# A change to a kernel

A Trainium2 kernel in raw Bass. Each change is traced through the code before it is run; then its result is given, and at the end why.

## The inputs

From the reference program:

~~~python
D_MODEL = 1024
BATCH = 1
SEQ = 256
DEPTH = 2
CTX_LEN = 256
GRID_W = 64
Q_BLOCK = 128
ROPE_THETA = 10000.0
EPS = 1e-6
F_GROUPS = 4
F_GROUP_DIM = 128
F_WIDTH = F_GROUPS * F_GROUP_DIM
MLA_HEADS = 8
MLA_Q_RANK = 256
MLA_KV_RANK = 256
MLA_NOPE_DIM = 64
MLA_ROPE_DIM = 32
MLA_QK_DIM = MLA_NOPE_DIM + MLA_ROPE_DIM
MLA_V_DIM = 64
MLA_WIDTH = MLA_HEADS * MLA_V_DIM
GQA_HEADS = 8
GQA_KV_HEADS = 2
GQA_GROUP = GQA_HEADS // GQA_KV_HEADS
GQA_HEAD_DIM = 64
GQA_WIDTH = GQA_HEADS * GQA_HEAD_DIM
GQA_KV_WIDTH = GQA_KV_HEADS * GQA_HEAD_DIM
N_BRANCHES = 3
D_FF = 4 * D_MODEL
N_MOD = 6
KV_COLS = MLA_KV_RANK + MLA_ROPE_DIM + 2 * GQA_KV_WIDTH
KV_SPLITS = (MLA_KV_RANK, MLA_KV_RANK + MLA_ROPE_DIM, MLA_KV_RANK + MLA_ROPE_DIM + GQA_KV_WIDTH)
REST_SPLITS = (F_WIDTH, F_WIDTH + MLA_Q_RANK, F_WIDTH + MLA_Q_RANK + GQA_WIDTH)
IN_COLS = KV_COLS + F_WIDTH + MLA_Q_RANK + GQA_WIDTH + N_BRANCHES * D_MODEL
D_FF_2 = 2816
NSA_HEADS = 8
NSA_GROUPS = 2
NSA_DH = 64
def setup_inputs(seed=0):
    out = dict(first_inputs(seed))
    for name, value in second_inputs(seed + 1).items():
        if name != "x":
            out[name + "_2"] = value
    return out
def setup_inputs(seed=0):
    import zlib
    import numpy as np
    out = dict(_drawn_inputs(seed))
    spreads = {}
    factors = {'ctx': 6.179,
     'b_ada': 4.541,
     'b_gate': 8.0,
     'mla_q_g': 8.0,
     'mla_kv_g': 8.0,
     'w_uq': 5.197,
     'w_uk': 5.846,
     'gqa_q_g': 8.0,
     'gqa_k_g': 8.0,
     'cmp_pos_k_2': 4.296,
     'gla_a_b_2': 2.969}
    for name, (base, spread) in spreads.items():
        noise = np.random.default_rng([zlib.crc32(name.encode()), seed]).standard_normal(out[name].shape)
        drawn = base * np.exp(spread * noise) if base else spread * noise
        out[name] = __import__('jax').numpy.asarray(drawn.astype(out[name].dtype))
    for name, factor in factors.items():
        out[name] = (out[name] * factor).astype(out[name].dtype)
    return out
~~~

## The kernel

This version passes the check below. Parts that the changes do not touch are left out, as marked.

~~~python
from contextlib import ExitStack, contextmanager
import concourse.bass as bass
from concourse import mybir
F32 = mybir.dt.float32
F32R = mybir.dt.float32r
ALU = mybir.AluOpType
ACT = mybir.ActivationFunctionType
AX = mybir.AxisListType.X
P = 128
D = 1024
KD = D // P
CTX, SEQ = 256, 256
TOK = CTX + SEQ
# ... lines 14 to 17 left out
MODS = 6 * D // P
# ... lines 19 to 21 left out
FF1 = 4 * D
# ... lines 23 to 48 left out
for _t, _names in enumerate(VEC_TILES):
# ... lines 50 to 64 left out
def shape_constants():
# ... lines 66 to 89 left out
    rows = np.repeat(np.arange(SEQ // grid_w), grid_w).astype(np.float32)
# ... lines 91 to 107 left out
    for strip in range(2):
        for row, col, v in ((0, 0, -1), (1, 3, 1), (2, 4, 2), (3, 5, 2)):
            stat[32 * strip + row, col] = v / D
        for row, col in ((0, 6), (2, 7)):
            stat[64 + 32 * strip + row, col] = 1 / D
# ... lines 113 to 129 left out
    return {"consts": consts, "minus_ones": -np.ones((1, D), np.float32), "bucket_of_distance": toeplitz,
# ... lines 131 to 150 left out
    def take(self):
        b = self.bank
        self.bank = (b + 1) % BANKS
        return b, self.next(f"bank{b}")
# ... lines 155 to 178 left out
        tiles = per.pop("tiles", 0)
# ... lines 180 to 184 left out
        before = dict(self.count)
# ... lines 186 to 193 left out
class Chip:
    def __init__(self, nc, ctx):
        def sb(name, n, dtype=F32):
            return ctx.enter_context(nc.sbuf_tensor(name, [P, n], dtype))
        def both(name, n):
            with nc.sbuf_tensor(name, [P, n], F32) as plain:
                pass
            return plain, sb(f"{name}_r", n, F32R)
        def sem(name):
            return ctx.enter_context(nc.semaphore(name))
        self.ring, self.ring_lo = zip(*(both(f"ring{s}", SLOT) for s in range(SLOTS)))
        self.ring_hi = [sb(f"ring{s}_hi", SLOT, F32R) for s in range(SLOTS)]
        self.xT = sb("xT", KD * TOK)[:, :].rearrange("p (k t) -> p k t", k=KD)
        hbuf, hbuf_r = both("hT", 2 * KD * TOK)
        def halves(n):
            return tuple(hbuf_r[:, j * KD * n:(j + 1) * KD * n].rearrange("p (k t) -> p k t", k=KD) for j in range(2))
        self.h, self.h2 = halves(TOK), halves(SEQ)
        self.squares = hbuf[:, 0:KD * TOK].rearrange("p (k t) -> p k t", k=KD)
        self.tokens = hbuf[:, 0:4 * D].rearrange("p (t d) -> p t d", t=4)
        self.token_squares = hbuf[:, 4 * D:8 * D].rearrange("p (t d) -> p t d", t=4)
        self.beside_h = hbuf[:, KD * TOK:KD * TOK + NORM_SCRATCH]
        self.token_rows = hbuf[0:3, 2 * KD * TOK - D - TOK:2 * KD * TOK - D]
        self.feature_rows = hbuf[0:3, 2 * KD * TOK - D:2 * KD * TOK]
        at = 2 * KD * SEQ
        self.bias = hbuf[:, at:at + 2 * P * HEADS].rearrange("p (h u) -> p h u", h=HEADS)
        at += 2 * P * HEADS
        blocks = JP * 32
        self.kbuf = [hbuf[:, at + x * blocks:at + (x + 1) * blocks].rearrange("p (j n) -> p j n", j=JP) for x in range(2)]
# ... lines 222 to 234 left out
        self.ps = ctx.enter_context(nc.psum_tensor("ps", [P, BANKS, 512], F32))
# ... lines 236 to 240 left out
        self.bank_done = [sem(f"bank_done{b}") for b in range(BANKS)]
        self.bank_read = [sem(f"bank_read{b}") for b in range(BANKS)]
# ... lines 243 to 255 left out
    def area(self, at, *dims, rounded=False):
        n = 1
        for d in dims:
            n *= d
        v = (self.arena_r if rounded else self.arena)[:, at:at + n]
        if len(dims) == 1:
            return v
        names = "abcd"[:len(dims)]
        return v.rearrange(f"p ({' '.join(names)}) -> p {' '.join(names)}", **dict(zip(names[1:], dims[1:])))
    def split(self, hi, lo, *dims):
        return self.area(hi, *dims, rounded=True), self.area(lo, *dims, rounded=True)
    def moved(self, result):
        return self.bank_read[result[0]], result[1]
# ... lines 269 to 272 left out
        t, r, _ = VEC[name]
# ... lines 274 to 293 left out
SQ, MEAN, STD, PLAIN = 0, 4096, 4608, 5120
HID, HID_HI, HID_SLOTS = 0, 4 * KD * TOK, 4
A2, A2_HI, SILU2, PLAIN2, SQ2, STD2 = 0, 5632, 11264, 12288, 16400, 18448
(QA, KSLC, KWIN, VSLC, VWIN, GA, KCMP, VCMP, HIDK, ALR, PCT, OA, PROB2, PROBT2, QB, KB, KIN, Z, T1, VB,
 RB, OB, DCH) = (0, 1024, 1280, 1536, 1792, 2048, 2112, 2128, 2256, 2320, 2576, 3088, 4112, 5648,
                 7184, 8208, 9232, 10256, 11280, 12304, 14352, 16400, 18704)
STATE, SQO, TAIL = PROB2, KB, OB
CAUSAL = DCH + 16
GATE1, OA_HI, OB_HI, MIXED2, MIXED2_HI = QA, GA, STATE + 1024, VB, RB
ENDS, SCRATCH_Y, NORM_SCRATCH = QN, 12288, 1024
# ... lines 304 to 310 stand in the diff
N_VEC = len(VEC)
FIRST_VEC = [name for name, _ in VEC_TILES[0]]
NARROW = {35: 16, 50: 3 * HEADS}
WHOLE = (38, 41, 44, 47)
HALVED = (39, 40, 42, 43, 45, 46, 48, 49, 51, 52)
HALVES_2 = {f"half{slot}": sum(j % SLOTS == slot for j in HALVED) for slot in range(SLOTS)}
SPLITS = {f"split{slot}": PANELS_2 // SLOTS - sum(j % SLOTS == slot for j in WHOLE) for slot in range(SLOTS)}
# ... lines 318 to 330 left out
def dft_steps(l):
    todo = [(half, g) for half in ((0, 1) if l == 0 else (1,)) for g in range(4)]
    return {3 + j: u for j, u in enumerate(todo)}
def pv_opens(u, todo):
    return LAG <= u < len(todo) + LAG and todo[u - LAG][3] == 0
def build(nc, W, out, scratch, copies):
    with ExitStack() as ctx:
        k = Chip(nc, ctx)
        S, ps, area = k.sem, k.ps, k.area
# ... lines 340 to 361 left out
        plain = area(PLAIN, KD, TOK)
# ... lines 363 to 405 left out
        def _(sp):
# ... lines 407 to 412 left out
            def load(s, parts):
                for j, (dst, src) in enumerate(parts):
# ... lines 415 to 422 left out
            def ada(l, c0):
# ... lines 424 to 435 left out
            def project_second():
                s, _, _ = T.panel()
                sp.wait_ge(k.bank_done[THIRD_TAKE % BANKS], THIRD_TAKE // BANKS + 1)
                small_keys(s, 0)
            sp.dma_start(k.const[:, 0:EARLY], W["consts"][:, 0:EARLY]).then_inc(S["const_in"], 16)
            xn, vn = area(XN, 4, D), area(VN, 3, P)
# ... lines 442 to 452 left out
            for j in first[0:SLOTS]:
                ada(0, j * 256)
            for j in first[SLOTS:ADA_FIRST - 2]:
                ada(0, j * 256)
# ... lines 457 to 474 left out
            for j in first[ADA_FIRST - 2:]:
                ada(0, j * 256)
# ... lines 477 to 482 left out
            def modulations(first, n):
                for j in range(first, first + n):
                    ada(j // (MODS // 2), j % (MODS // 2) * 256)
# ... lines 486 to 525 left out
            def mix_and_mlp(l):
# ... lines 527 to 529 left out
                def gates(g, n):
                    for j in range(2):
                        s = slot()
                        c0 = GATE0 + g * D + n + j * 256
# ... lines 534 to 557 left out
                if l == 0:
                    with sp.Fori(0, 4) as i, T.loop(i, 4, {"panel": 4}):
                        for j in range(4):
                            s = slot()
                            load(s, [(at(s, 0, 2, D), rows(W["w2"][lay])[:, bass.ds(i * 8 + 2 * j, 2), :])])
                else:
                    sp.wait_ge(S["row_copied"], 16)
                    for j in range(2 * KD):
                        s = slot()
                        load(s, [(at(s, 0, 2, D), rows(W["w2"][lay])[:, 2 * j:2 * j + 2, :])])
# ... lines 568 to 572 left out
            def ffn(l, f):
# ... lines 574 to 583 left out
                for j in range(FT // 2):
                    s = slot()
                    load(s, [(at(s, 0, 2, D), down[:, 2 * j:2 * j + 2, :])])
            def second_mixer(l):
# ... lines 588 to 633 left out
                cols(4392 + D, 768)
# ... lines 635 to 639 left out
                cols(4392 + D + 768, 256)
# ... lines 641 to 654 left out
            for t, rows_ready in enumerate(("first_rows", "last_rows")):
                sp.wait_ge(S[rows_ready], 2)
                sp.dma_start(out[0, t * P:t * P + P, :], area(0, 2, D)[:, t, :]).then_inc(S["out_done"], 16)
            sp.wait_ge(S["out_done"], 32)
        @block.tensor
        def _(pe):
# ... lines 661 to 674 left out
            def products(o, pairs, start=True, stop=True):
# ... lines 676 to 678 left out
                for j, (lhsT, rhs) in enumerate(passes):
# ... lines 680 to 685 left out
            def abreast(outs, pairs, start=True, stop=True):
# ... lines 687 to 689 left out
                for j in range(n):
                    for t, o in enumerate(outs):
# ... lines 692 to 710 left out
            def flip(o, src):
                return pe.transpose(o, src, ident)
# ... lines 713 to 720 left out
            for kt in range(KD):
                b = bank()
                for t in range(4):
                    mm = flip(ps[:, b, t * P:t * P + P], area(XN, 4, D)[:, t, kt * P:kt * P + P])
                mm.then_inc(k.bank_done[b], 1)
            def modulation():
                b = bank()
                for j in range(2):
                    s, rounds, _ = T.whole_panel()
                    pe.wait_ge(k.panel_landed[s], rounds * LAND)
                    fresh[0] = True
                    w = k.ring[s][:, :].rearrange("p (k n) -> p k n", k=KD)
                    for kt in range(KD):
                        strip = slice(32 * (kt % 4), 32 * (kt % 4) + 32)
                        mm = products(ps[strip, b, j * 256:j * 256 + 256], [(k.silu_c[:, 2 * kt:2 * kt + 32], w[:, kt, :])], kt < 4, kt >= 4)
                mm.then_inc(k.bank_done[b], 1)
                return T.last()
            def mods_turned(row, group):
                pe.wait_ge(*k.moved(row))
                b = bank()
                for t in range(4):
                    mm = products(ps[:, b, 2 * t:2 * t + 2], [(k.mod_rows[group % 2][:, t * P:t * P + P], k.col("sel")[:, 0:2])])
                mm.then_inc(k.bank_done[b], 1)
            def first_norm():
                pe.wait_ge(*k.moved(conditions))
                modulate()
                modulate()
# ... lines 748 to 760 stand in the diff
                    r = VEC_ROWS[t]
                    mm = pe.transpose(ps[:, b, t * P:t * P + r], area(VN, 3, P)[0:r, t, :], ident[0:r, 0:r])
                mm.then_inc(k.bank_done[b], 1)
            def awake(b, n):
                for _ in range(n):
                    pe.matmul(ps[:, b, 0:256], ident, k.const[:, 0:256], start=True, stop=True, skip_group_check=True)
            def shift(tiles, cols):
                b = bank()
                for kt, residual in enumerate(tiles):
# ... lines 770 to 777 left out
            def weighted(b, kts, cols, gains, mean):
                for kt in kts:
# ... lines 780 to 788 left out
            def coefficients(cols, sums, scratch, tiles):
# ... lines 790 to 800 left out
                for t in range(nt):
                    mm = flip(ps[0:nr, b, t * P:t * P + P], scratch.coef[:, t, 0:nr])
                mm.then_inc(k.bank_done[b], 1)
                turned = T.last()
# ... lines 805 to 815 left out
                pe.wait_ge(*k.moved(turned))
# ... lines 817 to 819 left out
                for t in range(nt):
                    mm = flip(ps[0:33, b, t * P:t * P + P], scratch.ends[:, t, :])
# ... lines 822 to 851 left out
            ada = {"rows": None, "group": 0}
            def modulate():
                before, ada["rows"] = ada["rows"], modulation()
                if before:
                    mods_turned(before, ada["group"] - 1)
                ada["group"] += 1
            def modulated_last():
                mods_turned(ada["rows"], ada["group"] - 1)
                ada["rows"] = None
            def project(l, cols, behind=None):
# ... lines 862 to 868 left out
                else:
# ... lines 870 to 875 left out
                    def early(kts, passes, start=False):
                        for kt in kts:
                            if passes[0][0] == 0:
                                pe.wait_ge(S["h_ready"], T.next("h_ready"))
                            for i, j in passes:
                                for m, b in enumerate(bs):
# ... lines 882 to 884 left out
                    modulate()
                    pe.wait_ge(k.lo_ready[s], T.split_rounds(s))
                    early(range(2), ((1, 0),))
                    modulated_last()
# ... lines 889 to 913 left out
                for t in range(4):
                    mm = flip(ps[:, b, t * P:t * P + P], vgT[:, t * P:t * P + P])
# ... lines 916 to 961 left out
            def attention(l, cols):
# ... lines 963 to 965 left out
                turned = {}
# ... lines 967 to 971 left out
                for u in range(len(todo) + LAG):
                    if LAG <= u < len(todo) + LAG:
                        _, half, _, _ = todo[u - LAG]
                        pe.wait_ge(S["prob_ready"], T.next("prob_ready"))
                        for a in range(2):
                            b = bank()
                            for t in range(HALVES[half][1] // P):
                                mm = flip(ps[:, b, t * P:t * P + P], prob[:, (u - LAG) % 2, a, t * P:t * P + P])
                            mm.then_inc(k.bank_done[b], 1)
                        turned[u - LAG] = T.last()
# ... lines 982 to 999 left out
                    if u in GROUPS[l]:
                        modulate()
                    if u == LAST[l]:
                        modulated_last()
# ... lines 1004 to 1028 left out
                    if u >= LAG:
# ... lines 1030 to 1033 left out
                        pe.wait_ge(*k.moved(turned[u - LAG]))
# ... lines 1035 to 1082 left out
            def mlp(l, cols, behind):
# ... lines 1084 to 1095 left out
                for kt in range(4 * KD - HID_SLOTS):
                    if kt % 2 == 0:
                        w = view(panel(), 0, 2, D)
# ... lines 1099 to 1111 left out
                for m in range(KD):
                    for j in range(2):
                        if m == 0:
                            w = view(panel(), 0, 2, D)
# ... lines 1116 to 1187 left out
            def ffn():
# ... lines 1189 to 1192 left out
                for kt in range(FT):
                    if kt % 2 == 0:
                        w = view(panel(), 0, 2, D)
# ... lines 1196 to 1202 left out
                for m, b in enumerate(bs):
# ... lines 1204 to 1228 left out
            def in_projections():
# ... lines 1230 to 1240 left out
                for t in range(2):
                    mm = flip(ps[:, b, t * P:t * P + P], rstd2[:, t * P:t * P + P])
# ... lines 1243 to 1265 left out
                turned = T.last()
# ... lines 1267 to 1281 left out
                pe.wait_ge(*k.moved(turned))
# ... lines 1283 to 1297 left out
            def sparse_attention(compressed, keys_in):
# ... lines 1299 to 1307 left out
                pv, turned = None, {}
                for u in range(HEADS + 2):
                    if u < HEADS:
# ... lines 1311 to 1313 left out
                        for j, key in enumerate((kslc, kwin)):
# ... lines 1315 to 1322 left out
                    if 1 <= u <= HEADS:
                        pe.wait_ge(S["nsa_prob"], T.next("nsa_prob"))
                        q = (u - 1) % 2
                        for a in range(2):
                            b = bank()
                            for j in range(2):
                                for t in range(q + 1):
                                    o = (j * (q + 1) + t) * P
                                    mm = flip(ps[:, b, o:o + P], prob2[q][:, a, j, t * P:t * P + P])
                            mm.then_inc(k.bank_done[b], 1)
                        turned[u - 1] = T.last()
                    if u == 2:
                        pe.wait_ge(S["cmp_prob"], T.next("cmp_prob"))
                        b = bank()
                        for q in range(2):
                            for g in range(2):
                                o = (q * 2 + g) * P
                                mm = flip(ps[:, b, o:o + P],
# ... lines 1341 to 1343 left out
                    if u == HEADS + 1:
                        pe.wait_ge(*k.moved(keys_in))
                        for t in range(2):
                            b = bank()
                            for h in range(GH):
                                mm = flip(ps[:, b, h * P:h * P + P], kb[:, h, t * P:t * P + P])
# ... lines 1350 to 1356 left out
                    if u >= 2:
# ... lines 1358 to 1360 left out
                        pe.wait_ge(*k.moved(turned[u - 2]))
                        row = slice(32 * c, 32 * c + NCMP)
                        pt = probT2[q]
                        for j, value in enumerate((vslc, vwin)):
# ... lines 1365 to 1410 left out
            def merge():
# ... lines 1412 to 1417 left out
                for x_split, sem, tiles in ((ob_split, "ob_split", 4), (mixed2_split, "merged", 2)):
                    for j in range(4):
                        w = view(panel(), 0, KD, 256)
                        bs = [bank() for _ in range(2)]
                        if sem == "merged" and j == 3:
                            for m, b in enumerate(bs):
# ... lines 1424 to 1441 left out
            for kt in range(KD):
                pe.wait_ge(S["final_ready"], T.next("final_ready"))
                for t in range(2):
                    at = slice(t * P, t * P + P)
                    mm = flip(ps[:, bs[2 * (kt // 4) + t], kt % 4 * P:kt % 4 * P + P], plain2[:, kt, at])
# ... lines 1447 to 1491 left out
        def _(act):
            T = Tally()
            def skip(n):
                for _ in range(n):
                    T.take()
                return T.last()
            eps, one = k.col("eps"), k.col("one")
            def split_of(n):
                s, rounds, _ = T.panel()
                act.wait_ge(k.panel_landed[s], rounds * LAND)
                hi, plain = (v[s][:, :].rearrange("p (k n) -> p k n", k=KD)[:, :, 0:n] for v in (k.ring_hi, k.ring))
                act.activation(hi, plain, ACT.Copy).then_inc(k.hi_ready[s], 1)
# ... lines 1504 to 1513 left out
                act.activation(k.ring_hi[s][:, :], k.ring[s][:, :], ACT.Copy).then_inc(k.hi_ready[s], 1)
            b, v = T.take()
            act.wait_ge(S["silu_zero"], T.next("silu_zero"))
            act.wait_ge(k.bank_done[b], v)
            for s, name in enumerate(("c_ctx", "c")):
                _, r, n = VEC[name]
# ... lines 1520 to 1527 stand in the diff
                minus, sums, std = (k.stat[:, 4 * j:4 * j + 4] for j in range(3))
                for t in range(4):
                    act.wait_ge(S["minus_mean"], T.next("minus_mean"))
                    act.activation(k.token_squares[:, t, :], area(XN, 4, D)[:, t, :], ACT.Square, bias=minus[:, t:t + 1],
                                   accum_out=sums[:, t:t + 1]).then_inc(S["token_squared"], 1)
                act.wait_ge(S["token_squared"], T.next("token_squared", 4))
                act.activation(std, sums, ACT.Sqrt, scale=1.0 / D, bias=eps).then_inc(S["token_std"], 1)
                modulate()
# ... lines 1536 to 1558 stand in the diff
                for kt in kts:
                    if not last:
                        pass
                    elif kt == KD - 1:
                        act.wait_ge(*k.moved(last))
                    else:
                        act.wait_ge(S["scaled"], T.next("scaled"))
                    for part, scale, shift in affine(kt):
                        ins = act.activation(plain[:, kt, part], plain[:, kt, part], ACT.Identity,
# ... lines 1568 to 1570 left out
                    act.activation(k.h[0][:, kt, cols], plain[:, kt, cols], ACT.Copy).then_inc(S["h_rounded"], 1)
                    if kt == KD // 2:
                        split()
            def squares(kts, cols, mean):
                for kt in kts:
# ... lines 1576 to 1582 left out
            def coefficients(cols, sums, scratch, tiles):
# ... lines 1584 to 1589 left out
                turned = T.take()
# ... lines 1591 to 1598 left out
                b, v = turned
                act.wait_ge(k.bank_done[b], v)
                act.activation(k.token_rows[0:nr, 0:n], ps[0:nr, b, 0:n], ACT.Copy).then_inc(k.bank_read[b], 1)
                b, v = ends
                act.wait_ge(k.bank_done[b], v)
                act.activation(token_ends[0:33, 0:n], ps[0:33, b, 0:n], ACT.Copy).then_inc(k.bank_read[b], 1)
                scale = T.again(b)
                for kt in range(3, KD):
# ... lines 1607 to 1614 stand in the diff
                ada["turn"] = True
            def modulated_last():
                ada["turn"] = False
                return skip(1)
            def project(l, cols, behind=None):
                n = cols.stop - cols.start
# ... lines 1621 to 1699 left out
            def attention(l, cols):
# ... lines 1701 to 1710 left out
                for u in range(len(todo) + LAG):
# ... lines 1712 to 1721 left out
                    if u < len(todo):
# ... lines 1723 to 1728 left out
                        for a, (b, v) in enumerate(tiles):
# ... lines 1730 to 1735 left out
                    if u in GROUPS[l]:
                        modulate()
                    if u == LAST[l]:
                        modulated_last()
# ... lines 1740 to 1873 left out
            for l in range(LAYERS):
                cols = slice(0 if l == 0 else CTX, TOK)
                halves, mod = (0, 1) if l == 0 else (1,), l * MODS
                if l == 0:
                    behind = first_norm(plain, modulated(SC1, SH1, (0, 1)))
# ... lines 1879 to 1883 left out
                modulate_tokens(plain, cols, modulated(mod + SC2, mod + SH2, halves), behind[1])
                behind = mlp(l, cols, behind)
                if l == 0:
                    modulate_tokens(plain, cols, modulated(MODS + SC1, MODS + SH1, halves), behind[1])
            def rounded(gain, hi, ready="h_rounded", tiles=None):
# ... lines 1889 to 1905 left out
            def deviation():
                b, v = T.take()
                act.wait_ge(k.bank_done[b], v)
                act.activation(rstd2, ps[:, b, 0:SEQ], ACT.Sqrt, scale=1.0 / D, bias=eps).then_inc(k.bank_read[b], 1)
# ... lines 1910 to 2006 left out
            def sigmoid_tiles(m0, tiles=None):
                for m, (b, v) in enumerate(tiles or [T.take() for _ in range(2)]):
# ... lines 2009 to 2107 left out
            act.activation(k.stat[:, 0:2], ps[:, b, 0:2], ACT.Sqrt, scale=1.0 / D, bias=eps).then_inc(k.bank_read[b], 1)
            act.wait_ge(S["rstd_ready"], T.next("rstd_ready"))
            for g in range(2):
                b, v = bs[2 * g]
                act.wait_ge(k.bank_done[b], v)
                act.activation(area(0, 2, D)[:, 0, g * 512:g * 512 + 512], ps[:, b, :], ACT.Copy, scale=k.stat[:, 0:1]) \
                    .then_inc(S["first_rows"], 1)
        @block.vector
        def _(dve):
            T = Tally()
            def skip(n):
                for _ in range(n):
                    T.take()
                return T.last()
# ... lines 2122 to 2125 left out
            def modulation(group, b, v, plus_one=False):
                t, r, _ = VEC["b_ada"]
                four = slice(4 * group, 4 * group + 4)
                dve.wait_ge(k.bank_done[b], v)
                bias = k.vecT[:, t * P + r + four.start:t * P + r + four.stop]
                bias, rows = over(bias.unsqueeze(2), [P, 4, 2]), ps[:, b, 0:8].rearrange("p (m s) -> p m s", s=2)
                if plus_one:
                    dve.scalar_tensor_tensor(k.mods[:, four, :], rows, 1.0, bias, ALU.add, ALU.add).then_inc(k.bank_read[b], 1)
                    dve.wait_ge(*k.moved((b, v)))
                    return
                dve.tensor_tensor(k.mods[:, four, :], rows, bias, ALU.add).then_inc(k.bank_read[b], 1)
                dve.wait_ge(*k.moved((b, v)))
            def scales(rows, step="dve_step"):
                for sc in rows:
                    ins = dve.tensor_scalar(k.mods[:, sc:sc + KD, :], k.mods[:, sc:sc + KD, :], 1.0, None, ALU.add)
                ins.then_inc(S[step], 1)
                dve.wait_ge(S[step], T.next(step))
            ada = {"group": 0, "turn": False, "done": []}
            def modulate(rows=True):
                if rows:
                    skip(1)
                if ada["turn"]:
                    g = ada["group"] - 1
                    ada["done"].append((FIRST_GROUPS[g] if g < len(FIRST_GROUPS) else g, *T.take()))
                ada["turn"] = rows
                ada["group"] += rows
            def modulations(plus_one=()):
                for group, b, v in ada["done"]:
                    modulation(group, b, v, group in plus_one)
                ada["done"] = []
            def first_norm():
                rows, minus, total, std = area(XN, 4, D), k.stat[:, 0:4], k.stat[:, 12:16], k.stat[:, 8:12]
                for t in range(4):
                    if t % 2 == 0:
                        sem = ("ctx_in", "x_in")[t // 2]
                        dve.wait_ge(S[sem], T.next(sem, 16))
                    dve.tensor_reduce(total[:, t:t + 1], rows[:, t, :], AX, ALU.add).then_inc(S["dve_step"], 1)
                    dve.wait_ge(S["dve_step"], T.next("dve_step"))
                    dve.tensor_scalar(minus[:, t:t + 1], total[:, t:t + 1], -1.0 / D, None, ALU.mult) \
                        .then_inc(S["minus_mean"], 1)
                skip(1)
                def moved(kts):
                    for kt in kts:
                        b, v = T.take()
                        dve.wait_ge(k.bank_done[b], v)
                        dve.tensor_copy(k.xT[:, kt, :], ps[:, b, :]).then_inc(k.bank_read[b], 1)
                moved(range(4))
                dve.wait_ge(S["token_std"], T.next("token_std"))
                dve.reciprocal(std, std).then_inc(S["dve_step"], 1)
                dve.wait_ge(S["dve_step"], T.next("dve_step"))
                for t in range(4):
                    dve.tensor_scalar(k.tokens[:, t, :], rows[:, t, :], minus[:, t:t + 1], std[:, t:t + 1], ALU.add, ALU.mult) \
                        .then_inc(S["token_normed"], 1)
                moved(range(4, KD))
                dve.wait_ge(*k.moved(T.last()))
                modulate()
# ... lines 2182 to 2194 stand in the diff
                vectors(1, 3)
                for kt in range(KD // 2, KD):
                    low_half(kt, slice(0, TOK))
                return tiles
            def vectors(first, last):
                b, v = T.take()
# ... lines 2201 to 2206 left out
            def low_half(kt, cols):
                dve.wait_ge(S["h_rounded"], T.next("h_rounded"))
                dve.tensor_tensor(k.h[1][:, kt, cols], plain[:, kt, cols], k.h[0][:, kt, cols],
                                  ALU.subtract).then_inc(S["h_ready"], 1)
# ... lines 2211 to 2224 left out
            def gain_means(scratch, b, v):
                means, mean_of = scratch.means, scratch.mean_of
                dve.wait_ge(k.bank_done[b], v)
                dve.tensor_reduce(means, ps[:, b, 0:6 * KD].rearrange("p (k c) -> p c k", c=6), AX, ALU.add) \
                    .then_inc(k.bank_read[b], 1)
                dve.wait_ge(*k.moved((b, v)))
                dve.tensor_scalar(means, means, 1.0 / D, None, ALU.mult).then_inc(S["dve_step"], 1)
# ... lines 2232 to 2237 left out
                dve.tensor_scalar(mean_of[4], mean_of[4], -1.0, EPS, ALU.mult, ALU.add).then_inc(S["dve_step"], 1)
                dve.wait_ge(S["dve_step"], T.next("dve_step"))
            def shifted(m, b, v, cols, residual_of, tiles):
# ... lines 2241 to 2243 left out
                ins = dve.scalar_tensor_tensor(x, ps[:, b, 0:cols.stop - cols.start], -1.0 / (tiles * P), x, ALU.mult, ALU.add)
                ins.then_inc(S["shifted"], 1)
                return ins
            def coefficients(cols, scratch, tiles):
# ... lines 2248 to 2257 left out
                minus_m, std = coef[:, :, 0], coef[:, :, 1]
                var, gm, gb, q, outer = tmp[0:5]
                if tiles:
                    dve.tensor_tensor(outer, minus_m, minus_m, ALU.mult)
                    dve.scalar_tensor_tensor(gm, minus_m, mean_of[1], coef[:, :, 3], ALU.mult, ALU.add)
                    dve.scalar_tensor_tensor(gb, minus_m, mean_of[3], coef[:, :, 5], ALU.mult, ALU.add)
                    dve.scalar_tensor_tensor(q, minus_m, mean_of[2], coef[:, :, 4], ALU.mult, ALU.add) \
# ... lines 2265 to 2269 left out
                    dve.scalar_tensor_tensor(gb, gm, mean_of[0], gb, ALU.mult, ALU.add).then_inc(S["dve_step"], 1)
                    dve.wait_ge(S["dve_step"], T.next("dve_step"))
                    dve.tensor_tensor(q, q, coef[:, :, 7], ALU.add).then_inc(S["dve_step"], 1)
# ... lines 2273 to 2276 left out
                    dve.scalar_tensor_tensor(coef[:, :, 2], std, mean_of[5], gm, ALU.mult, ALU.add).then_inc(S["rows_ready"], 1)
                    dve.scalar_tensor_tensor(tmp[6], std, mean_of[4], gb, ALU.mult, ALU.add).then_inc(S["dve_step"], 1)
                    dve.wait_ge(S["dve_step"], T.next("dve_step"))
                    dve.tensor_tensor(tmp[6], tmp[6], std, ALU.mult).then_inc(S["dve_step"], 1)
                    dve.wait_ge(S["dve_step"], T.next("dve_step"))
                    dve.tensor_tensor(outer, tmp[6], q, ALU.add).then_inc(S["var_ready"], 1)
                    dve.reciprocal(var, std).then_inc(S["dve_step"], 1)
# ... lines 2284 to 2287 left out
                else:
# ... lines 2289 to 2292 left out
                    dve.reciprocal(scratch.ends[:, :, 0], std).then_inc(S["rows_ready"], 2)
                scale = T.again((T.bank - 1) % BANKS)
                return bs, parts, scale
            def applied(name, l, cols, parts, scale, out, ready, low):
                n = cols.stop - cols.start
                done = []
                for i in range(KD + 2):
                    if i < KD:
# ... lines 2301 to 2303 left out
                        dve.scalar_tensor_tensor(x, x, k.vec(f"{name}_g", l * KD + i), ps[:, b, 0:n], ALU.mult, ALU.add) \
# ... lines 2305 to 2316 left out
            def rescaled(scale, cols, kts):
# ... lines 2318 to 2320 left out
                for kt in kts:
# ... lines 2322 to 2325 left out
            def project(l, cols, behind=None):
# ... lines 2327 to 2332 left out
                def latent(j, x_split, sq, name, cs, tile=None):
# ... lines 2334 to 2337 left out
                    if j == 1:
                        dve.tensor_tensor(sq[:, 0, cs], sq[:, 0, cs], sq[:, 1, cs], ALU.add).then_inc(S["squared_qk"], 1)
# ... lines 2340 to 2374 left out
            def rope():
                todo = rotated
                for j, (name, x) in enumerate(todo):
# ... lines 2378 to 2385 left out
                for j, (name, x) in enumerate(todo):
                    ins = dve.tensor_tensor(x[:, CTX:TOK], x[:, CTX:TOK], area(ROT + j * SEQ, SEQ), ALU.add)
                ins.then_inc(S["roped"], 1)
            def attention(l, cols):
# ... lines 2390 to 2394 left out
                def moved(u):
                    kind, half, c, q = todo[u]
                    b, n = out_of
                    dve.wait_ge(k.bank_done[b], n)
                    o = om if kind == "m" else og
                    dve.tensor_copy(o[:, c, slice(*HALVES[half])], ps[:, b, 0:SEQ]).then_inc(k.bank_read[b], 1)
                def maxima(u):
# ... lines 2402 to 2405 left out
                    for a, (b, v) in enumerate(score[u]):
# ... lines 2407 to 2423 left out
                for u in range(len(todo) + LAG):
# ... lines 2425 to 2432 left out
                    if u in GROUPS[l]:
                        modulate()
                    if u == LAST[l]:
                        modulate(rows=False)
# ... lines 2437 to 2467 left out
            def branches(l, cols):
# ... lines 2469 to 2477 left out
                for c in range(2):
                    for g in range(1, 3):
# ... lines 2480 to 2483 left out
                        for t in range(4):
# ... lines 2485 to 2493 left out
                            dve.tensor_tensor(m, m, ps[:, b, 0:n], ALU.add).then_inc(k.bank_read[b], 1)
# ... lines 2495 to 2503 left out
            def residual(tile, b, cols, halves, g):
                for s in halves:
                    c0, c1 = HALVES[s]
                    x = k.xT[:, tile, c0:c1]
                    ins = dve.scalar_tensor_tensor(x, ps[:, b, c0 - cols.start:c1 - cols.start],
                                                   k.mods[:, g + tile, s:s + 1], x, ALU.mult, ALU.add)
                return ins
            behind = None
            for l in range(LAYERS):
# ... lines 2513 to 2545 left out
                for m in range(6, KD):
                    added(m, mod + G1)
                    if m == KD - 1:
                        dve.wait_ge(*k.moved(tiles[m]))
                        x = k.xT[:, m, cols]
                        dve.scalar_tensor_tensor(x, ps[:, mean[0], 0:n], -1.0 / (2 * P), x, ALU.mult, ALU.add) \
# ... lines 2552 to 2555 left out
                applied("ln1", l, cols, parts, scale, plain, "scaled", lambda kt: low_half(kt, cols))
# ... lines 2557 to 2567 left out
                with dve.Fori(0, 2) as i, T.loop(i, 2, {"tiles": 8, "relu_ready": 8}):
# ... lines 2569 to 2599 left out
                dve.scalar_tensor_tensor(x, ps[:, mean[0], 0:n], -1.0 / P, x, ALU.mult, ALU.add) \
# ... lines 2601 to 2603 left out
                if l == 0:
                    applied("ln2", l, cols, parts, scale, plain, "scaled", lambda kt: low_half(kt, cols))
# ... lines 2606 to 2620 left out
            def remainders(kts, gain, x_split):
                for kt in kts:
# ... lines 2623 to 2625 left out
            def residuals(scale, gain, x_split):
                for m in range(KD):
                    b, v = T.take()
                    dve.wait_ge(k.bank_done[b], v)
                    dve.scalar_tensor_tensor(y[:, m, :], ps[:, b, 0:SEQ], scale, y[:, m, :], ALU.mult, ALU.add) \
# ... lines 2631 to 2645 left out
            def ffn(gain, x_split):
                def pair(j, two, first=False):
# ... lines 2648 to 2651 left out
                    for o, tiles in ((x, up), (s, [T.take() for _ in range(2)])):
                        for m, (b, v) in enumerate(tiles):
# ... lines 2654 to 2661 left out
                with dve.Fori(0, 5) as i, T.loop(i, 5, {"tiles": 8, "silu_ready": 2, "act2_rounded": 2}):
# ... lines 2663 to 2665 left out
            def in_projections(l):
# ... lines 2667 to 2681 left out
                def moved_queries(m0, tiles):
                    for m, (b, v) in enumerate(tiles):
# ... lines 2684 to 2686 left out
                for x, name in enumerate(("cmp_pos_k_2", "cmp_pos_v_2")):
                    t, r, _ = VEC[name]
                    for g, (b, v) in enumerate(blocks_of[x]):
                        deviated(b, v)
                        for half in range(2):
                            at = slice(HD * half, HD * half + HD)
                            src = ps[at, b, 0:SEQ].rearrange("p (n j e) -> p e j n", j=JP // 2, e=2)
                            for s in range(2):
                                pos = k.vecT[at, bass.ds(l * JP + (t * P + r + s * JP // 2), JP // 2)]
                                ins = dve.tensor_tensor(
                                    k.kbuf[x][at, s * JP // 2:(s + 1) * JP // 2, g * NCMP:(g + 1) * NCMP], src[:, half, :, s:s + NCMP],
                                    over(pos.unsqueeze(2), [HD, JP // 2, NCMP]), ALU.add)
# ... lines 2699 to 2705 left out
                for h in range(GH):
                    b, v = T.take()
                    dve.wait_ge(k.bank_done[b], v)
                    dve.tensor_scalar(z[:, h, :], ps[:, b, 0:SEQ], k.vec("gla_a_b_2", l * GH + h), None,
                                      ALU.add) \
# ... lines 2711 to 2719 left out
                dve.tensor_tensor_scan(flat(t1), chain, flat(z), 0.0, ALU.mult, ALU.add) \
# ... lines 2721 to 2751 left out
            def sparse_attention():
                pc = k.p_cmp[:, :, :, 0:NCMP]
                for a in range(2):
                    b, v = T.take()
                    dve.wait_ge(k.bank_done[b], v)
                    dve.tensor_tensor(pc[:, :, 4 * a:4 * a + 4, :],
                                      ps[:, b, 0:8 * NCMP].rearrange("p (q c n) -> p q c n", q=2, c=4),
                                      k.cmp_bias[:, :, 4 * a:4 * a + 4, :], ALU.add) \
# ... lines 2760 to 2767 left out
                def compressed():
                    dve.wait_ge(S["cmp_exp"], T.next("cmp_exp"))
                    dve.tensor_reduce(st, pc, AX, ALU.add).then_inc(S["dve_step"], 1)
# ... lines 2771 to 2780 left out
                def moved(u):
                    b, n = out_of[u // 2]
                    dve.wait_ge(k.bank_done[b], n)
                    return dve.tensor_copy(oa[:, u // 2, :], ps[:, b, 0:SEQ]).then_inc(k.bank_read[b], 1)
                def scores(u):
                    c, q = u // 2, u % 2
                    n = (q + 1) * P
                    for a in range(2):
                        b, v = T.take()
                        dve.wait_ge(k.bank_done[b], v)
                        dve.tensor_tensor(prob2[q][:, a], ps[:, b, 0:2 * n].rearrange("p (j t) -> p j t", j=2),
                                          over(k.bias[:, c + 4 * a, 2 * P - n:2 * P].unsqueeze(1), [P, 2, n]),
                                          ALU.add) \
# ... lines 2794 to 2811 left out
                for u in range(HEADS + 2):
# ... lines 2813 to 2825 left out
                    if u < HEADS:
                        into, m = (rb, 2 * u) if u < 4 else (gate0, 2 * u - KD)
                        for j, (b, v) in enumerate(opened):
# ... lines 2829 to 2847 left out
            def linear_attention(l):
                for n in range(NCH - 1):
                    for hp in range(2):
# ... lines 2851 to 2856 left out
                        else:
                            for j in range(2):
                                h = 2 * hp + j
                                ins = dve.scalar_tensor_tensor(two[:, j, :], state[:, n - 1, h, :], dch[:, h, n:n + 1],
                                                               kv[:, j, :], ALU.mult, ALU.add)
# ... lines 2862 to 2873 left out
            def merge(l):
# ... lines 2875 to 2895 left out
                for j in range(4):
# ... lines 2897 to 2903 left out
                    dve.tensor_tensor(gate1[:, two, :], gate1[:, two, :], gate0[:, two, :], ALU.add) \
# ... lines 2905 to 2920 left out
            for g in range(2):
                b, v = bs[2 * g + 1]
                dve.wait_ge(k.bank_done[b], v)
                dve.tensor_scalar(area(0, 2, D)[:, 1, g * 512:g * 512 + 512], ps[:, b, :], k.stat[:, 1:2], None, ALU.mult) \
# ... lines 2925 to 2931 left out
def kernel(**inputs):
# ... lines 2933 to 2942 left out
    out = nc.dram_tensor("out", (1, SEQ, D), F32, kind="ExternalOutput").ap()
# ... lines 2944 to 2948 left out
~~~

## The check

Each version is built for the chip and then run in the instruction-level simulator with its race detector on. The run must end, and the outputs must be finite and agree with the reference within bounds. A version can fail by a data race, a semaphore race, a deadlock, NaN or inf, wrong values, a read of memory that it has not written, or a refusal by the build. The simulator fills memory that was never written with NaN and refuses most reads of bytes that still belong to an earlier tile.

## Change 1, to the kernel above

~~~diff
--- before.py
+++ after.py
@@ -304,7 +304,7 @@
 XN, VN, TABLE, HOT, HOTC, BIAS_ROW = 0, 4096, 9216, 9344, 9856, VM
 SUM_ROWS = 10
 BIAS_TAKE = 29
-THIRD_TAKE = 22
+THIRD_TAKE = 18
 FIRST_GROUPS = (0, 2, 1, 3)
 SH1, SC1, G1, SH2, SC2, G2 = (KD * j for j in range(6))
 HALVES = [(0, CTX), (CTX, TOK)]
@@ -748,13 +748,16 @@
                 pe.wait_ge(S["first_vec_in"], T.next("first_vec_in", 16 * len(FIRST_VEC)))
                 vectors(0, 1)
                 pe.wait_ge(S["token_normed"], T.next("token_normed", 4))
-                for kt in range(KD):
+                normed_turned(range(KD // 2))
+                modulated_last()
+                modulate()
+                normed_turned(range(KD // 2, KD))
+            def normed_turned(kts):
+                for kt in kts:
                     b = bank()
                     for t in range(4):
                         mm = flip(ps[:, b, t * P:t * P + P], k.tokens[:, t, kt * P:kt * P + P])
                     mm.then_inc(k.bank_done[b], 1)
-                modulated_last()
-                modulate()
             def vectors(first, last):
                 b = bank()
                 for t in range(first, last):
@@ -1520,8 +1523,8 @@
                 ins = act.activation(k.silu_c[:, s:2 * KD:2], ps[:, b, r:r + n], ACT.Silu)
             ins.then_inc(k.bank_read[b], 1)
             skip(KD)
-            def modulation(group):
-                b, v = T.take()
+            def modulation(group, tile=None):
+                b, v = tile or T.take()
                 act.wait_ge(k.bank_done[b], v)
                 act.activation(k.mod_rows[group % 2], ps[:, b, :], ACT.Copy).then_inc(k.bank_read[b], 1)
             def first_norm(normed, affine):
@@ -1536,23 +1539,26 @@
                 modulate()
                 skip(1)
                 turned = []
-                for kt in range(KD):
+                for kt in range(KD // 2):
                     b, v = T.take()
                     act.wait_ge(k.bank_done[b], v)
                     act.activation(normed[:, kt, :], ps[:, b, :], ACT.Copy).then_inc(k.bank_read[b], 1)
                     turned.append((b, v))
                 act.wait_ge(*k.moved(modulated_last()))
+                third = T.take()
+                turned_late = skip(KD // 2)
+                tiles = [T.take() for _ in range(2)]
                 for result in turned:
                     act.wait_ge(*k.moved(result))
                 modulate_tokens(normed, slice(0, TOK), affine, kts=range(2))
                 split()
                 modulate_tokens(normed, slice(0, TOK), affine, kts=range(2, KD // 2))
-                modulate()
-                tiles = [T.take() for _ in range(2)]
+                modulate(third)
                 modulate()
                 scales, vectors = modulated_last(), skip(1)
                 act.wait_ge(*k.moved(scales))
                 act.wait_ge(*k.moved(vectors))
+                act.wait_ge(*k.moved(turned_late))
                 modulate_tokens(normed, slice(0, TOK), affine, kts=range(KD // 2, KD))
                 return tiles
             def modulate_tokens(plain, cols, affine, last=None, kts=range(KD)):
@@ -1607,8 +1613,8 @@
                     T.again(parts[kt % 3])
                 return bs, scale
             ada = {"group": 0, "turn": False}
-            def modulate():
-                modulation(ada["group"])
+            def modulate(tile=None):
+                modulation(ada["group"], tile)
                 ada["group"] += 1
                 if ada["turn"]:
                     skip(1)
@@ -2182,13 +2188,19 @@
                 modulate()
                 vectors(0, 1)
                 modulations()
-                skip(KD)
+                skip(KD // 2)
                 modulate(rows=False)
                 modulations(plus_one=(2, 3))
-                for kt in range(KD // 2):
+                modulate()
+                turned = [T.take() for _ in range(KD // 2)]
+                tiles = [T.take() for _ in range(2)]
+                for kt in range(2):
                     low_half(kt, slice(0, TOK))
-                modulate()
-                tiles = [T.take() for _ in range(2)]
+                for kt, (b, v) in enumerate(turned, KD // 2):
+                    dve.wait_ge(k.bank_done[b], v)
+                    dve.tensor_copy(plain[:, kt, :], ps[:, b, :]).then_inc(k.bank_read[b], 1)
+                for kt in range(2, KD // 2):
+                    low_half(kt, slice(0, TOK))
                 modulate()
                 modulate(rows=False)
                 modulations(plus_one=(2, 3))
~~~

### Trace

1. Hunks in order.
 - `THIRD_TAKE` goes from 22 to 18; the sync engine uses it to choose a `bank_done` wait in `project_second`.
 - Tensor `first_norm`: the `k.tokens` transposes become two halves, with `modulated_last()` and `modulate()` between them.
 - Scalar `modulation(group, tile=None)`: a bank taken earlier can be passed in.
 - Scalar `first_norm`: it copies only four transposed tiles to `normed`, takes the third group's bank early, skips four takes as `turned_late`, and waits on these only before tiles 4..7.
 - Scalar `modulate(tile=None)` passes the tile through.
 - Vector `first_norm`: it skips four takes, owns the other four, copies them to `plain`, and its `low_half` calls are split around the copies.

2. Do the three queues agree on bank takes? In the old tensor order, take 0 is the condition vectors and 1..8 the raw tokens. Modulations are 9 and 10, the first turned group 11, `vectors(0, 1)` 12, the normed tiles 13..20, the turned group 21 and the third modulation 22, which equals the old `THIRD_TAKE`. The new order is 13..16 normed, 17 turned, 18 third modulation, 19..22 normed. Take 23 follows in both.

3. Scalar: take 9, then 10 with skip 11, `skip(1)` 12, loop 13..16, `modulated_last()` 17, `third` 18, `skip(KD // 2)` 19..22, `tiles` 23 and 24, then 25 with 26, 27, 28. Next is 29, equal to `BIAS_TAKE`. `modulate(third)` runs with `ada["turn"]` False, so it takes nothing extra, and then sets it True. The count matches.

4. Vector: 9, 10 with 11, 12, skip 13..16, `modulate(rows=False)` 17, `modulate()` skips 18, `turned` 19..22, `tiles` 23 and 24, then 25 with 26, 27, and `vectors(1, 3)` 28. Moving `modulate()` earlier changes only bookkeeping: `modulations(plus_one=(2, 3))` has already consumed take 17, and `g = 1` maps to group 2 through `FIRST_GROUPS`. All three tallies agree.

5. Does the `THIRD_TAKE` wait hit the right increment? With eight banks, take 18 is bank 2 and 18 // 8 + 1 = 3. Bank 2 is taken at 2, 10 and 18, so value 3 is exactly the end of the third modulation.

6. Each of takes 13..22 has one reader: 13..16 scalar, 17 vector, 18 scalar, 19..22 vector, each with one `bank_read` increment. `turned_late` is the pair of take 22 (bank 6, value 3). The vector engine issues the copies for 19..22 in order, and the Trainium skill's PSUM page says its queue is strict FIFO. The pair names only the last copy, but all four precede it there. The write destinations `plain[:, 4..7, :]` differ from the tiles 0..3 that the scalar engine modulates meanwhile.

7. Are the new operands legal? `dve.tensor_copy(plain[:, kt, :], ps[:, b, :])` is fp32 from PSUM to SBUF, one PSUM input; this is allowed. `plain` starts at 5120 and ends at 9216 in the arena, clear of `XN` (0..4095) and `VN` (4096..4479).

8. Can the queues deadlock? The vector engine waits in `low_half(0)` and `low_half(1)` for `h_rounded`, which scalar tiles 0 and 1 supply after take 17 is moved. Vector then copies 19..22, which need tensor progress through take 18. Take 18 needs bank 2 free (take 10 was read) and its ring panels. Scalar tiles 2 and 3 need no vector action in the printed lines. Some sync lines about panel order are left out; no cycle shows in the printed ones.

9. The source of the late transposes remains. Tensor reads `k.tokens[:, t, kt * P:kt * P + P]` for kt 4..7 after the third modulation. Where is `k.tokens`? `self.tokens = hbuf[:, 0:4 * D]`, columns 0..4095. `self.h` comes from `hbuf_r[:, j * KD * n:(j + 1) * KD * n]` with n = 512, so `k.h[0]` is columns 0..4095 of `hbuf_r`. In `both`, the plain tensor's context closes at once (`pass`) and the rounded one is then allocated with the same size, so the two names cover the same bytes. `k.h[0]` therefore lies exactly on `k.tokens`.

10. Who writes `k.h[0]` early? `modulate_tokens(..., kts=range(2))` ends each tile with `act.activation(k.h[0][:, kt, cols], plain[:, kt, cols], ACT.Copy)`. Tile 0 writes columns 0..511, tile 1 512..1023, tile 2 1024..1535, tile 3 1536..2047. These are all of token tiles t = 0 and t = 1. The late transpose kt = 4, t = 0 reads columns 512..639; kt = 7, t = 1 reads 1920..2047. Both lie inside the overwritten range.

11. What orders the scalar writes after those reads? Before the first write, scalar waits for `moved(modulated_last())`, take 17, and for takes 13..16. On the tensor queue takes 19..22 come after 17 and 18, so none of these waits covers them. With `last` None the per-tile branch is `pass`. The only covering wait, `act.wait_ge(*k.moved(turned_late))`, stands after tiles 0..3 were written. Formerly all eight `turned` results were waited on first, so every read of `k.tokens` had finished.

12. Is there an order in the other direction? Tensor take 18 waits on panels and take 10's read; takes 19..22 wait on banks 3..6, last used by 11..14. None names an `h_rounded` increment or follows the `h[0]` copies. Three lines inside `modulate_tokens` are left out, but they are unchanged and sit between the two activations. The vector `low_half` writes go to `k.h[1]`, columns 4096..8191, clear of the tokens.

13. Weighing: banks, tallies and semaphore values hold. The fault is the reuse of `k.tokens` bytes by `k.h[0]` while tensor still has transposes to read. The accesses are unordered on every schedule, so the race detector should report scalar writes against tensor reads; wrong values would come only as a consequence. The forecast is a data race in SBUF.

Verdict before the run: it fails with a data race (chance of passing: 5 in 100).

### Result

The version failed with a data race.

~~~text
RaceCondition: Single-core race (core 0)
WRITE(hT_r) without proper synchronization with prior op READ(hT) which is PE instruction #107, but this WRITE is only synchronized with PE instructions through #90.
Prior Instruction I-1324 :  PE Matmult wait:S[bank_read3]>=2 out=[dt.float32@ps_set+1536:[[4096, 128], [1, 128]]] in=[dt.float32@const_set:[[3017, 128], [1, 128]], dt.float32@hT_set+512:[[8192, 128], [1, 128]]] start_tensor_calc=True stop_tensor_calc=True is_transpose=True tile_size=(128, 128) tile_position=(0, 0) 
Current Instruction I-14942 : ACT Activation wait:S[h_plain]>=2 out=[dt.float32r@hT_r_set+512:[[8192, 128], [1, 512]]] in=[dt.float32@arena_set+5632:[[19456, 128], [1, 512]], 0, 1, 0] func=ActivationFunctionType.Copy  update:S[h_rounded]++1
~~~

## Trying a fix

Steps 9 to 11 found it: the ACT write at `hT_r_set+512` is `k.h[0]` tile 1, and PE #107 at `hT_set+512` reads `k.tokens` for kt 4, t 0, beyond #90. ACT needs take 22's `bank_done` before writing; its `bank_read` there would deadlock with vector's `low_half(0)`.

~~~diff
--- before.py
+++ after.py
@@ -1551,4 +1551,5 @@
                 for result in turned:
                     act.wait_ge(*k.moved(result))
+                act.wait_ge(k.bank_done[turned_late[0]], turned_late[1])
                 modulate_tokens(normed, slice(0, TOK), affine, kts=range(2))
                 split()
~~~

The wait is `bank_done[6] >= 3`, raised by the last of the late transposes, so every read of `k.tokens` precedes every write of `k.h[0]`. Those transposes need takes 11 to 14 read and the third modulation's panels, none of which follows `h_rounded` in printed lines. The later `bank_read` wait still guards the copies into `plain`. The remaining risk is a left-out panel dependency or another hidden race; it weighs little. Chance of passing: 87 in 100.

The patched version passed the check.

The pass confirms that take 22's `bank_done` closes the race and completes without deadlock; the patched version was not run on a chip. The patch cures the fault and keeps the new take order. It gives up overlapping the scalar engine's first tiles with the late transposes, and with the third modulation, which stands before them on the tensor queue. That is slightly more order than needed: columns 0..511 of tile 0 are read by no late transpose, so the wait could stand between tiles 0 and 1.

## Why change 1 failed

An engine's write must be synchronized with every prior read of its bytes by another engine, as the message demands here. Before the change, the loop over all eight `turned` results covered every read of `k.tokens`. A chip would be exposed too: the Trainium skill's architecture page says engines synchronize only through semaphores and calls unsynced access a real hazard. Scalar could overwrite tokens not yet transposed.

The trace in hindsight. Steps 9 to 11 decided it, and the message confirms the overlap that step 9 inferred from the allocation order. Recounted: takes 17, 18 and 19..22, `THIRD_TAKE` 18 on bank 2 with value 3, and take 22 on bank 6 with value 3 all hold. One claim is false: step 11 calls `act.wait_ge(*k.moved(turned_late))` the only covering wait, but scalar's waits for takes 25, 27 and 28, just before it, also lie behind takes 19..22 on the tensor queue. They too stand after tiles 0..3 were written, so the step's conclusion holds. Steps 8 and 12 leaned partly on left-out lines; the `h_plain` wait on the write did not order it after the tensor read. The patched version keeps the same take order and ends in the simulator, which supports step 8's finding of no cycle.

To carry over. When reads are moved later on one engine's queue, check whether their source buffer shares bytes with a tile another engine writes, and whether each of those writes is still ordered after the moved reads of its own bytes.
